# A change to a kernel

A Trainium2 kernel in Tile for eight cores. Each change is traced through the code before it is run; then its result is given, and at the end why.

## The inputs

From the reference program:

~~~python
D_MODEL = 2048
BATCH = 1
SEQ = 256
DEPTH = 2
RMS_EPS = 1e-6
GLA_WIDTH = D_MODEL // 2
GLA_HEADS = 4
GLA_KEY_WIDTH = GLA_WIDTH // 2
GLA_DK = GLA_KEY_WIDTH // GLA_HEADS
GLA_DV = GLA_WIDTH // GLA_HEADS
GLA_GATE_RANK = 16
GLA_GATE_TAU = 16.0
GLA_CHUNK = 64
GLA_SPLITS = (GLA_KEY_WIDTH, GLA_KEY_WIDTH, GLA_WIDTH, GLA_WIDTH, GLA_GATE_RANK)
GLA_COLS = sum(GLA_SPLITS)
RWKV_WIDTH = D_MODEL - GLA_WIDTH
RWKV_HEAD = 64
RWKV_HEADS = RWKV_WIDTH // RWKV_HEAD
RWKV_DECAY_LORA = max(32, int(round(1.8 * RWKV_WIDTH ** 0.5 / 32)) * 32)
RWKV_AAA_LORA = max(32, int(round(1.8 * RWKV_WIDTH ** 0.5 / 32)) * 32)
RWKV_GATE_LORA = max(32, int(round(0.6 * RWKV_WIDTH ** 0.8 / 32)) * 32)
RWKV_SPLITS = (RWKV_WIDTH, RWKV_WIDTH, RWKV_WIDTH, RWKV_DECAY_LORA, RWKV_AAA_LORA, RWKV_GATE_LORA)
RWKV_COLS = sum(RWKV_SPLITS)
RWKV_LN_EPS = RWKV_HEAD * 1e-5
MIX_IN_COLS = GLA_COLS + RWKV_COLS
MOBA_HEADS = 16
MOBA_HD = D_MODEL // MOBA_HEADS
MOBA_BLOCK = 256
~~~

The reference program's inputs, by name, type and shape, before any split over the cores:

~~~text
x: bfloat16 [1, 256, 2048]
norm_mix: bfloat16 [2, 2048]
norm_ffn: bfloat16 [2, 2048]
norm_final: bfloat16 [2048]
mix_in_w: bfloat16 [1, 2048, 6448]
gla_gate_w2: bfloat16 [1, 16, 512]
gla_gate_b: bfloat16 [1, 512]
gla_norm: bfloat16 [1, 256]
rwkv_mu: bfloat16 [1, 3360]
rwkv_w0: bfloat16 [1, 1024]
rwkv_w2: bfloat16 [1, 64, 1024]
rwkv_a0: bfloat16 [1, 1024]
rwkv_a2: bfloat16 [1, 64, 1024]
rwkv_g2: bfloat16 [1, 160, 1024]
rwkv_k_k: bfloat16 [1, 1024]
rwkv_k_a: bfloat16 [1, 1024]
rwkv_r_k: bfloat16 [1, 16, 64]
rwkv_ln_w: bfloat16 [1, 1024]
rwkv_ln_b: bfloat16 [1, 1024]
mix_out_w: bfloat16 [1, 2048, 2048]
attn_qkv_w: bfloat16 [1, 2048, 6144]
attn_out_w: bfloat16 [1, 2048, 2048]
ffn_gate_w: bfloat16 [2, 2048, 5632]
ffn_up_w: bfloat16 [2, 2048, 5632]
ffn_down_w: bfloat16 [2, 5632, 2048]
~~~

## The kernel

This version passes the check below. Parts that the changes do not touch are left out, as marked.

~~~python
import math
import numpy as np
from concourse import mybir
import concourse.bass as bass
AX = ("core_a", "core_b", "hbm")
BF = mybir.dt.bfloat16
F32 = mybir.dt.float32
U16 = mybir.dt.uint16
I32 = mybir.dt.int32
ACT = mybir.ActivationFunctionType
OP = mybir.AluOpType
XY = mybir.AxisListType
PE = mybir.EngineType.PE
G8 = [list(range(8))]
KAPPA = -0.6065306597126334
def input_shard_spec():
    col = (None, None, AX)
    return {
        "mix_in_w": col, "mix_out_w": col, "attn_out_w": col,
        "ffn_gate_w": col, "ffn_up_w": col, "ffn_down_w": (None, AX, None),
        "norm_ffn": (None, AX), "norm_final": (AX,),
        "rwkv_w0": (None, AX), "rwkv_a0": (None, AX), "rwkv_k_k": (None, AX), "rwkv_k_a": (None, AX),
        "rwkv_ln_w": (None, AX), "rwkv_ln_b": (None, AX), "rwkv_r_k": (None, AX, None),
        "rwkv_w2": col, "rwkv_a2": col, "rwkv_g2": col,
        "gla_gate_w2": (None, None, ("core_a", "core_b")), "gla_gate_b": (None, ("core_a", "core_b")),
        "gla_norm": (None, "hbm"),
    }
def const_tables():
    i = np.arange(128)
    eye = np.eye(128)
    st = (i[:, None] < i[None, :]).astype(np.float32)
    inc = (i[:, None] <= i[None, :]).astype(np.float32)
    lo = (i[:, None] > i[None, :]).astype(np.float32)
    def blk(b):
        return (i[:, None] // b == i[None, :] // b).astype(np.float32)
    lev = []
    for b in (8, 16, 32, 64):
        lev.append(blk(2 * b) * (1 - blk(b)) * st)
    cols = [eye, st, inc, st, inc, lo, blk(8)] + lev + [blk(64)]
    hm = np.stack([(i < 64), (i >= 64)], 1).astype(np.float32)
    ones = np.ones((128, 1), np.float32)
    cb = np.concatenate(cols + [hm, ones, ones], 1)
    t = i[:, None]
    s = np.arange(256)[None, :]
    D = (s - (t + 128)).astype(np.float32)
    M = np.where(D <= 0, 0.0, -1e30).astype(np.float32)
    cf = np.concatenate([np.minimum(D, 0.0), M, np.ones((128, 128), np.float32)], 1).astype(np.float32)
    sl = np.zeros((8, 2), np.float32)
    for c in range(8):
        for j in range(2):
            sl[c, j] = 2.0 ** (-8.0 * (2 * c + j + 1) / 16)
    return cb, cf, sl
C_I, C_M4, C_LO, C_B8, C_LEV, C_B64, C_HM, C_ONE = 0, 128, 640, 768, 896, 1408, 1536, 1538
def kernel(tc, ins, outs):
# ... lines 55 to 57 left out
    cb_d = nc.inline_tensor(cb_np.astype(ml_dtypes.bfloat16), name="ctab_bf")
    cf_d = nc.inline_tensor(cf_np, name="ctab_f32")
    sl_d = nc.inline_tensor(sl_np, name="ctab_slope")
    pid = nc.partition_id()
    V, S, T, GP = nc.vector, nc.scalar, nc.tensor, nc.gpsimd
    dma = nc.sync.dma_start
    NCB = cb_np.shape[1]
    with tc.sbuf_pool(name="wp", bufs=1) as wp, tc.sbuf_pool(name="sb", bufs=1) as sb, \
            tc.psum_pool(name="ps", bufs=8) as psp:
        def pt(name):
            return psp.tile([128, 512], F32, name=name, tag="b")
        def ptb(name):
            return psp.tile([128, 8, 128], BF, name=name, tag="b")
        def mm(out, lhsT, rhs, start=True, stop=True):
            T.matmul(out, lhsT, rhs, start=start, stop=stop)
        def rsqrt_mean(y, ss, n, eps, nm):
            t = sb.tile([128, 2], F32, name="nt_" + nm)
            V.tensor_scalar(t[:, 0:1], ss, 0.5 / n, 0.5 * eps, OP.mult, OP.add)
            V.tensor_scalar(y.bitcast(I32), t[:, 0:1].bitcast(I32), -0.5, 1597463007.0 - 2.0 ** 22, OP.mult, OP.add)
            for _ in range(2):
                V.scalar_tensor_tensor(t[:, 1:2], y, t[:, 0:1], y, OP.mult, OP.mult)
                V.scalar_tensor_tensor(y, t[:, 1:2], 1.5, y, OP.subtract, OP.mult)
        x_sb = sb.tile([128, 2, 2048], BF, name="x_sb", tag="t1")
        pr = sb.tile([35, 128], BF, name="pr")
        V.memset(pr[:], 0.0)
        dma(out=pr[0:16, :], in_=ins["norm_mix"][0, :].rearrange("(k p) -> k p", p=128))
        cb = sb.tile([128, NCB], BF, name="cb")
        dma(out=x_sb[:, 0, :], in_=ins["x"][0, 0:128, :])
        nc.scalar.dma_start(out=cb[:], in_=cb_d[:, :])
        wm = wp.tile([128, 16, 806], BF, name="wm", tag="w_a")
        for c in range(8):
            dma(out=wm[:, 2 * c:2 * c + 2, :], in_=ins["mix_in_w"][0, c * 256:(c + 1) * 256, :].rearrange("(k p) c -> p k c", p=128))
            if c == 1:
                dma(out=x_sb[:, 1, :], in_=ins["x"][0, 128:256, :])
        ident = cb[:, C_I:C_I + 128]
        q2 = nc.scalar.dma_start
        q2(out=pr[16:18, :], in_=ins["norm_mix"][1, bass.ds(pid * 256, 256)].rearrange("(k p) -> k p", p=128))
        q2(out=pr[18:22, :], in_=ins["norm_ffn"][:, :].rearrange("l (k p) -> (l k) p", p=128))
        q2(out=pr[22:25, :], in_=ins["rwkv_mu"][0, 0:3072].rearrange("(j c) -> j c", j=3)[:, bass.ds(pid * 128, 128)])
        q2(out=pr[25:27, :], in_=ins["rwkv_mu"][0, 3072:3328].rearrange("(k p) -> k p", p=128))
        q2(out=pr[27:28, :], in_=ins["rwkv_mu"][0:1, 3232:3360])
        for r_, nm in ((28, "rwkv_w0"), (29, "rwkv_a0"), (30, "rwkv_k_k"), (31, "rwkv_k_a"), (33, "gla_gate_b")):
            q2(out=pr[r_:r_ + 1, :], in_=ins[nm][0:1, :])
        q2(out=pr[32:33, :], in_=ins["rwkv_r_k"][0, :, :].rearrange("h n -> (h n)").unsqueeze(0))
        cf = sb.tile([128, 640], F32, name="cf")
        q2(out=cf[:], in_=cf_d[:, :])
        slo = sb.tile([128, 2], F32, name="slo")
        q2(out=slo[:], in_=sl_d[bass.ds(pid, 1), :].to_broadcast([128, 2]))
        fb = sb.tile([128, 640], BF, name="fb")
        q2(out=fb[:, 0:128], in_=ins["rwkv_ln_w"][0:1, :].to_broadcast([128, 128]))
        q2(out=fb[:, 128:256], in_=ins["rwkv_ln_b"][0:1, :].to_broadcast([128, 128]))
        q2(out=fb[:, 256:384], in_=ins["gla_norm"][0:1, :].to_broadcast([128, 128]))
        q2(out=fb[:, 384:640], in_=ins["norm_final"][:].unsqueeze(0).to_broadcast([128, 256]))
        lw2 = sb.tile([128, 5, 128], BF, name="lw2")
        GP.memset(lw2[:], 0.0)
        q2(out=lw2[0:64, 0, :], in_=ins["rwkv_w2"][0])
        q2(out=lw2[64:128, 1, :], in_=ins["rwkv_a2"][0])
        q2(out=lw2[:, 2, :], in_=ins["rwkv_g2"][0, 0:128, :])
        q2(out=lw2[96:128, 3, :], in_=ins["rwkv_g2"][0, 128:160, :])
        q2(out=lw2[0:16, 4, :], in_=ins["gla_gate_w2"][0])
        wmo = wp.tile([128, 16, 256], BF, name="wmo", tag="w_o")
        for c in range(2):
            dma(out=wmo[:, 8 * c:8 * c + 8, :], in_=ins["mix_out_w"][0, c * 1024:(c + 1) * 1024, :].rearrange("(k p) c -> p k c", p=128))
        wg, wu, wd = [None, None], [None, None], [None, None]
        def load_ffn(l):
            wg[l] = wp.tile([128, 16, 704], BF, name=f"wg{l}", tag="w_g")
            wu[l] = wp.tile([128, 16, 704], BF, name=f"wu{l}", tag="w_u")
            for c in range(8):
                dma(out=wg[l][:, 2 * c:2 * c + 2, :], in_=ins["ffn_gate_w"][l, c * 256:(c + 1) * 256, :].rearrange("(k p) c -> p k c", p=128))
                dma(out=wu[l][:, 2 * c:2 * c + 2, :], in_=ins["ffn_up_w"][l, c * 256:(c + 1) * 256, :].rearrange("(k p) c -> p k c", p=128))
            wd[l] = wp.tile([128, 6, 2048], BF, name=f"wd{l}", tag="w_a")
            for k in range(5):
                dma(out=wd[l][:, k, :], in_=ins["ffn_down_w"][l, k * 128:(k + 1) * 128, :])
            dma(out=wd[l][0:64, 5, :], in_=ins["ffn_down_w"][l, 640:704, :])
        load_ffn(0)
        psw = ptb("psw")
        T.transpose(psw[:, 0, 0:35], pr[:, :], ident[0:35, 0:35])
        pb = sb.tile([128, 35], BF, name="pb")
        V.tensor_copy(pb[:], psw[:, 0, 0:35])
        pf = sb.tile([128, 41], F32, name="pf")
# ... lines 138 to 143 left out
        rkb = sb.tile([128, 2], BF, name="rkb")
        V.tensor_scalar(rkb[:], cb[:, C_HM:C_HM + 2], pf[:, 32:33], None, OP.mult)
        bias = sb.tile([128, 2, 256], F32, name="bias")
        for j in range(2):
            V.scalar_tensor_tensor(bias[:, j, :], cf[:, 0:256], slo[:, j:j + 1], cf[:, 256:512], OP.mult, OP.add)
        ones_f = cf[:, 512:640]
        m4 = cb[:, C_M4:C_M4 + 512].bitcast(U16)
        mlo = cb[:, C_LO:C_LO + 128].bitcast(U16)
        minc = cb[:, C_M4 + 128:C_M4 + 256].bitcast(U16)
        one_b = cb[:, C_ONE:C_ONE + 1]
        hres = [sb.tile([128, 2, 128], F32, name=f"hres{h}") for h in range(2)]
        Pgb = wp.tile([128, 2, 8, 806], BF, name="Pgb", tag="w_p")
        Pg = [Pgb[:, h, :, :] for h in range(2)]
        xgb = sb.tile([128, 2, 16, 128], BF, name="xgb", tag="t2")
        sq = sb.tile([128, 2048], BF, name="sqx", tag="t3")
        def proj(h):
            xg = xgb[:, h, :, :]
            for c in range(2):
                p = ptb(f"xt{h}{c}")
                for k in range(8):
                    T.transpose(p[:, k, :], x_sb[:, h, (8 * c + k) * 128:(8 * c + k + 1) * 128], ident)
                V.tensor_tensor(xg[:, 8 * c:8 * c + 8, :], p[:], pb[:, 8 * c:8 * c + 8].unsqueeze(2).to_broadcast([128, 8, 128]), OP.mult)
            ss = sb.tile([128, 2], F32, name=f"ssx{h}")
            S.activation(sq[:], x_sb[:, h, :], ACT.Square, accum_out=ss[:, 0:1])
            rsqrt_mean(ss[:, 1:2], ss[:, 0:1], 2048, 1e-6, f"x{h}")
            p = ptb(f"xr{h}")
            for c in range(2):
                T.transpose(p[:, c, :], x_sb[:, h, bass.ds(pid * 256 + c * 128, 128)], ident)
            S.copy(hres[h][:], p[:, 0:2, :])
            pp = [pt(f"pp{h}{j}") for j in range(2)]
            for k in range(16):
                for j in range(2):
                    mm(pp[j][:, 0:403], xg[:, k, :], wm[:, k, j * 403:(j + 1) * 403], k == 0, k == 15)
            po = sb.tile([128, 806], BF, name=f"po{h}", tag=f"act{h}")
            S.activation(po[:, 0:403], pp[0][:, 0:403], ACT.Copy, scale=ss[:, 1:2])
            V.tensor_scalar(po[:, 403:806], pp[1][:, 0:403], ss[:, 1:2], None, OP.mult)
            with tc.collective(replica_groups=G8, shared_outs=[Pg[h]], sems=1, stream=f"s{h}") as cc:
                i = cc.remote_dma_broadcast_einops(Pg[h], po[:], remote_sem=cc.sems[0], repeat="R p f -> S p R f")
                cc.wait_inc(cc.sems[0], i, acquire=[Pg[h]])
        proj(0)
        proj(1)
        stA = {}
        trw = [sb.tile([128, 6, 132], BF, name=f"trw{h}") for h in range(2)]
        V.memset(trw[0][:, :, 0:1], 0.0)
        attm = sb.tile([128, 128], BF, name="attm")
        sc4 = [sb.tile([128, 4, 128], BF, name=f"sc4{j}") for j in range(2)]
        nlo = sb.tile([128, 2, 128], BF, name="nlo")
        GP.memset(attm[:], 0.0)
        GP.memset(nlo[:], 0.0)
        for j in range(2):
            GP.memset(sc4[j][:], 0.0)
        CS = sb.tile([128, 129], F32, name="CS")
        V.memset(CS[:, 0:1], 0.0)
        def mixer(h, oT):
            P = Pg[h].rearrange("p r f -> p (r f)")
            def w(shape, dt, nm):
                return sb.tile(shape, dt, name=f"{nm}")
            pg = ptb(f"pgla{h}")
            hd = pid // 2
            T.transpose(pg[:, 0, :], P[:, bass.ds(hd * 128, 128)], ident)
            T.transpose(pg[:, 1, :], P[:, bass.ds(hd * 128 + 512, 128)], ident)
            T.transpose(pg[0:16, 2, :], P[:, 3072:3088], ident)
            pr_ = ptb(f"prw{h}")
            for j in range(3):
                T.transpose(pr_[:, j, :], P[:, bass.ds(pid * 128 + 3088 + 1024 * j, 128)], ident)
            T.transpose(pr_[:, 3, :], P[:, 6160:6288], ident)
            T.transpose(pr_[:, 4, :], P[:, 6288:6416], ident)
            T.transpose(pr_[:, 5, :], P[:, 6320:6448], ident)
            tr = trw[h]
            V.tensor_copy(tr[:, 3:6, 1:129], pr_[:, 3:6, :])
# ... lines 214 to 241 left out
            V.tensor_tensor(gq[:], gq[:], fb[:, 256:384], OP.mult)
            V.tensor_tensor_scan(CS[:, 1:129], ones_f, sa[:, 0, :], 0.0, OP.mult, OP.add)
            km = w([128, 2], F32, "km")
            V.tensor_scalar(km[:, 0:1], CS[:, 64:65], -KAPPA, None, OP.mult)
            V.tensor_scalar(km[:, 1:2], CS[:, 64:65], KAPPA, None, OP.mult)
            E1 = w([128, 129], F32, "E1")
            E2 = w([128, 128], F32, "E2")
            S.activation(E1[:], CS[:], ACT.Exp, scale=KAPPA, bias=km[:, 0:1])
            S.activation(E2[:], CS[:, 1:129], ACT.Exp, scale=-KAPPA, bias=km[:, 1:2])
            kkr = w([128, 128], F32, "kkr")
            V.tensor_scalar(kkr[:], lr[:, 1, :], pf[:, 30:31], None, OP.mult)
            sqk = w([128, 128], BF, "sqk")
            S.activation(sqk[:], kkr[:], ACT.Square)
            pk = pt(f"pk{h}")
            mm(pk[:, 0:128], cb[:, C_B64:C_B64 + 128], sqk[:])
# ... lines 257 to 276 left out
            for j in range(2):
# ... lines 278 to 282 left out
                mm(pj[:, 0:128], rk[q, 0, :], bt[q, :])
                V.copy_predicated(sc4[j][:].rearrange("p a t -> p (a t)"), m4, psc[:])
                V.copy_predicated(nlo[:, j, :], mlo, pj[:, 0:128])
            b8 = cb[:, C_B8:C_B8 + 128]
            nd = w([128, 2, 2, 128], BF, "nd")
# ... lines 288 to 294 left out
            p1 = w([128, 2, 2, 128], BF, "p1")
            V.tensor_tensor(p1[:], nd[:], ident.unsqueeze(1).unsqueeze(1).to_broadcast([128, 2, 2, 128]), OP.add)
            pa = pt(f"pa{h}")
            pav = pa[:].rearrange("p (j a t) -> p j a t", j=2, a=2)
# ... lines 299 to 322 left out
            for l in range(4):
# ... lines 324 to 326 left out
                X = w([128, 2, 128], BF, "X")
# ... lines 328 to 335 left out
                if l < 3:
                    V.tensor_tensor(dn[:], pyv[:], d[:], OP.add)
                else:
                    V.tensor_tensor(dn[:, :, 1, :], pyv[:, :, 1, :], d[:, :, 1, :], OP.add)
                d = dn
            pv = ptb(f"pv{h}")
            T.transpose(pv[:, 0, :], lr[:, 2, :], ident)
            if h == 0:
                T.transpose(pv[:, 1, :], kt[:], ident)
                T.transpose(pv[:, 2, :], bt[:], ident)
            nv = 3 if h == 0 else 1
            vt = w([128, 3, 128], BF, f"vt{h}")
            S.copy(vt[:, 0:nv, :], pv[:, 0:nv, :])
            s0 = None
            if h == 1:
                s0 = w([128, 128], BF, "s0")
                em = w([128, 1], F32, "em")
                S.activation(em[:], CS[:, 64:65], ACT.Exp, scale=KAPPA)
                V.tensor_scalar(s0[:], stA["rw"][:], em[:], None, OP.mult)
            prh = pt(f"prh{h}")
            with tc.manual_schedule(engines={PE}):
                if h == 1:
                    mm(prh[:, 0:128], rk[:, 0, :], s0[:], True, False)
                for j in range(2):
                    v_ = slice(64 * j, 64 * j + 64)
                    mm(prh[:, v_], sc4[j][:, 0, :], vt[:, 0, v_], h == 0, h == 0 or j == 1)
            rhs = w([128, 128], BF, "rhs")
            S.copy(rhs[:], prh[:, 0:128])
# ... lines 364 to 367 left out
            U = w([128, 128], BF, "U")
            S.copy(U[:], pu[:, 0:128])
            pY = pt(f"pY{h}")
            with tc.manual_schedule(engines={PE}):
                if h == 1:
                    mm(pY[:, 0:128], rk[:, 1, :], s0[:], True, False)
                for j in range(2):
                    v_ = slice(64 * j, 64 * j + 64)
                    mm(pY[:, v_], sc4[j][:, 1, :], vt[:, 0, v_], h == 0, False)
                    mm(pY[:, v_], sc4[j][:, 3, :], U[:, v_], False, h == 0 or j == 1)
            if h == 0:
                pS = pt("pS")
                mm(pS[:, 0:128], vt[:, 1, :], vt[:, 0, :], True, False)
                mm(pS[:, 0:128], vt[:, 2, :], U[:], False, True)
                srw = w([128, 128], F32, "srw")
                V.scalar_tensor_tensor(srw[:], pS[:, 0:128], E1[:, 128:129], cb[:, C_B64:C_B64 + 128], OP.mult, OP.mult)
                stA["rw"] = srw
            pG = pt(f"pG{h}")
            mm(pG[:, 0:128], sgb[:, 0, :], lw2[:, 2, :], True, False)
# ... lines 387 to 390 left out
            BB = w([128, 128], F32, "BB")
            LG = w([128, 128], F32, "LG")
# ... lines 393 to 424 left out
            gc = w([128, 128], F32, "gc")
            V.tensor_tensor_scan(gc[:], ones_f, la[:], 0.0, OP.mult, OP.add)
            gm = w([128, 2], F32, "gm")
            V.tensor_scalar(gm[:, 0:1], gc[:, 63:64], -1.0 / 16, None, OP.mult)
# ... lines 429 to 437 left out
            mm(pat[:, 0:128], ktl[:], qt[:])
            V.copy_predicated(attm[:], minc, pat[:, 0:128])
            Vg = P[:, bass.ds(hd * 256 + 1024, 256)]
            po_ = pt(f"pog{h}")
            with tc.manual_schedule(engines={PE}):
                mm(po_[:, 0:256], attm[:], Vg, True, h == 0)
                if h == 1:
                    gs0 = w([128, 256], BF, "gs0")
# ... lines 446 to 449 left out
            if h == 0:
                pkt = ptb("pkt")
                T.transpose(pkt[:, 0, :], ktl[:], ident)
                ktm = w([128, 128], BF, "ktm")
                S.copy(ktm[:], pkt[:, 0, :])
                pSg = pt("pSg")
                mm(pSg[:, 0:256], ktm[:], Vg)
                sgl = w([128, 256], F32, "sgl")
                V.tensor_scalar(sgl[:], pSg[:, 0:256], gE[:, 0, 127:128], None, OP.mult)
                stA["gl"] = sgl
            osq = w([128, 256], BF, "osq")
            sso = w([128, 2], F32, "sso")
            osb = w([128, 256], F32, "osb")
            S.copy(osb[:], po_[:, 0:256])
            S.activation(osq[:], osb[:], ACT.Square, accum_out=sso[:, 0:1])
            S.activation(sso[:, 1:2], sso[:, 0:1], ACT.Ln, scale=1.0 / 256, bias=pf[:, 39:40])
            S.activation(sso[:, 1:2], sso[:, 1:2], ACT.Exp, scale=-0.5)
            V.scalar_tensor_tensor(oc[:, 0, :], osb[:, bass.ds((pid % 2) * 128, 128)], sso[:, 1:2], gq[:], OP.mult, OP.mult)
            pot = ptb(f"pot{h}")
            for c in range(2):
                T.transpose(pot[:, c, :], oc[:, c, :], ident)
            S.copy(oT[:], pot[:, 0:2, :])
        def gather(h, dst, src):
            with tc.collective(replica_groups=G8, shared_outs=[dst], sems=1, stream=f"s{h}") as cc:
                i = cc.remote_dma_broadcast_einops(dst, src, remote_sem=cc.sems[0], repeat="R p f -> S p R f")
                cc.wait_inc(cc.sems[0], i, acquire=[dst])
        def a2a(h, dst, src):
            with tc.collective(replica_groups=G8, shared_outs=[dst], sems=1, stream=f"s{h}") as cc:
                i = cc.remote_dma_broadcast_einops(dst, src, remote_sem=cc.sems[0], rearrange="R p S f -> S p R f")
                cc.wait_inc(cc.sems[0], i, acquire=[dst])
        oTt = [sb.tile([128, 2, 128], BF, name=f"oT{h}") for h in range(2)]
        oAllb = sb.tile([128, 2, 8, 256], BF, name="oAllb", tag="t2")
        oAll = [oAllb[:, h, :, :] for h in range(2)]
        pay = [sb.tile([128, 258], BF, name=f"pay{h}") for h in range(2)]
        hAll = [sb.tile([128, 8, 258], BF, name=f"hAll{h}") for h in range(2)]
        ztb = sb.tile([128, 2, 8, 256], BF, name="ztb", tag="t3")
        zrb = sb.tile([128, 2, 8, 256], BF, name="zrb", tag="t1")
        zt = [ztb[:, h, :, :] for h in range(2)]
        zr = [zrb[:, h, :, :] for h in range(2)]
        def hi_lo(h, ss):
            V.tensor_copy(pay[h][:, 256:257], ss)
            V.tensor_tensor(pay[h][:, 257:258], ss, pay[h][:, 256:257], OP.subtract)
        def send_h(h, gcol):
            sqh = sb.tile([128, 2, 128], BF, name=f"sqh{h}", tag=f"sqh{h}")
            for c in range(2):
                V.tensor_scalar(pay[h][:, c * 128:(c + 1) * 128], hres[h][:, c, :], pf[:, gcol + c:gcol + c + 1], None, OP.mult)
            S.activation(sqh[:], hres[h][:], ACT.Square)
            pss = pt(f"pss{h}")
            with tc.manual_schedule(engines={PE}):
                for c in range(2):
                    mm(pss[:, 0:1], sqh[:, c, :], one_b, c == 0, c == 1)
            hi_lo(h, pss[:, 0:1])
            gather(h, hAll[h][:], pay[h][:])
        def out_proj(h, wo, mixer_order):
            gather(h, oAll[h], oTt[h][:].rearrange("p c t -> p (c t)"))
            for c in range(2):
                p = pt(f"pop{h}{c}")
                n = 0
                with tc.manual_schedule(engines={PE}):
                    for R in range(8):
                        for cc_ in range(2):
                            kt_ = cc_ * 8 + R if mixer_order else 2 * R + cc_
                            mm(p[:, 0:128], wo[:, kt_, c * 128:(c + 1) * 128], oAll[h][:, R, cc_ * 128:(cc_ + 1) * 128], n == 0, n == 15)
                            n += 1
                V.tensor_tensor(hres[h][:, c, :], p[:, 0:128], hres[h][:, c, :], OP.add)
        def rstd(h):
            r = sb.tile([128, 2], F32, name=f"r{h}")
            V.reduce_sum(r[:, 0:1], hAll[h][:, :, 256:258], axis=XY.XY)
            rsqrt_mean(r[:, 1:2], r[:, 0:1], 2048, 1e-6, f"r{h}")
            return r
        def ffn(h, l):
            r = rstd(h)
            act = sb.tile([128, 704], BF, name=f"act{h}", tag=f"act{h}")
            sgt = sb.tile([128, 704], BF, name="sgt")
            for j in range(2):
                pgt = pt(f"pgt{h}")
                pup = pt(f"pup{h}")
                js = slice(j * 352, (j + 1) * 352)
                with tc.manual_schedule(engines={PE}):
                    for k in range(16):
                        xT = hAll[h][:, k // 2, (k % 2) * 128:(k % 2) * 128 + 128]
                        mm(pgt[:, 0:352], xT, wg[l][:, k, js], k == 0, k == 15)
                        mm(pup[:, 0:352], xT, wu[l][:, k, js], k == 0, k == 15)
                S.activation(sgt[:, js], pgt[:, 0:352], ACT.Silu, scale=r[:, 1:2])
                V.scalar_tensor_tensor(act[:, js], pup[:, 0:352], r[:, 1:2], sgt[:, js], OP.mult, OP.mult)
            pat_ = ptb(f"pact{h}")
            aT = sb.tile([128, 6, 128], BF, name=f"aT{h}")
            for k in range(6):
                n = 128 if k < 5 else 64
                T.transpose(pat_[0:n, k, :], act[:, k * 128:k * 128 + n], ident)
            S.copy(aT[:, 0:5, :], pat_[:, 0:5, :])
            V.tensor_copy(aT[0:64, 5, :], pat_[0:64, 5, :])
            zv = zt[h].rearrange("p s f -> p (s f)")
            for q in range(4):
                p = pt(f"pdn{h}{q}")
                with tc.manual_schedule(engines={PE}):
                    if l == 0:
                        for c in range(4):
                            for k in range(6):
                                n = 128 if k < 5 else 64
                                mm(p[:, c * 128:(c + 1) * 128], wd[l][0:n, k, (4 * q + c) * 128:(4 * q + c + 1) * 128], aT[0:n, k, :], k == 0, k == 5)
                    else:
                        for k in range(6):
                            n = 128 if k < 5 else 64
                            mm(p[:], aT[0:n, k, :], wd[l][0:n, k, q * 512:(q + 1) * 512], k == 0, k == 5)
                if q % 2 == 0:
                    S.copy(zv[:, q * 512:(q + 1) * 512], p[:])
                else:
                    V.tensor_copy(zv[:, q * 512:(q + 1) * 512], p[:])
            a2a(h, zr[h], zt[h])
            ph = pt(f"ph{h}")
            with tc.manual_schedule(engines={PE}):
                for R in range(8):
                    mm(ph[:, 0:256], ident, zr[h][:, R, :], R == 0, R == 7)
            return ph
        kT = sb.tile([128, 2, 256], BF, name="kT")
        vT = [sb.tile([128, 256], BF, name=f"vT{h}") for h in range(2)]
        def attn(h):
            r = rstd(h)
            pqk, pvv = pt(f"pqk{h}"), pt(f"pvv{h}")
            with tc.manual_schedule(engines={PE}):
                for k in range(16):
                    xT = hAll[h][:, k // 2, (k % 2) * 128:(k % 2) * 128 + 128]
                    mm(pqk[:], xT, wqkv[:, k, 0:2, :].rearrange("p a c -> p (a c)"), k == 0, k == 15)
                    mm(pvv[:, 0:256], xT, wqkv[:, k, 2, :], k == 0, k == 15)
            qk = sb.tile([128, 512], BF, name="qk")
            V.tensor_scalar(qk[:], pqk[:], r[:, 1:2], None, OP.mult)
            S.activation(vT[h][:], pvv[:, 0:256], ACT.Copy, scale=r[:, 1:2])
            pq = ptb(f"pqT{h}")
            for j in range(4):
                T.transpose(pq[:, j, :], qk[:, j * 128:(j + 1) * 128], ident)
            qT = sb.tile([128, 2, 128], BF, name="qT")
            S.copy(qT[:], pq[:, 0:2, :])
            V.tensor_copy(kT[:, :, h * 128:(h + 1) * 128], pq[:, 2:4, :])
            nk = 128 * (h + 1)
            pl = pt(f"pl{h}")
            plv = pl[:].rearrange("p (j s) -> p j s", j=2)
            for j in range(2):
                mm(plv[:, j, 0:nk], qT[:, j, :], kT[:, j, 0:nk])
            lg = sb.tile([128, 2, 256], F32, name="lg")
            V.scalar_tensor_tensor(lg[:, :, 0:nk], plv[:, :, 0:nk], 128 ** -0.5, bias[:, :, 256 - nk:256], OP.mult, OP.add)
            mx = sb.tile([128, 2], F32, name="mx")
            V.reduce_max(mx[:], lg[:, :, 0:nk], axis=XY.X)
            V.tensor_scalar(mx[:], mx[:], -1.0, None, OP.mult)
            pe_ = sb.tile([128, 2, 256], BF, name="pe_")
            sm = sb.tile([128, 2], F32, name="sm")
            for j in range(2):
                S.activation(pe_[:, j, 0:nk], lg[:, j, 0:nk], ACT.Exp, bias=mx[:, j:j + 1], accum_out=sm[:, j:j + 1])
            V.reciprocal(sm[:], sm[:])
            for j in range(2):
                V.tensor_scalar(pe_[:, j, 0:nk], pe_[:, j, 0:nk], sm[:, j:j + 1], None, OP.mult)
            ppt = ptb(f"ppt{h}")
            for j in range(2):
                for b in range(h + 1):
                    T.transpose(ppt[:, j * 2 + b, :], pe_[:, j, b * 128:(b + 1) * 128], ident)
            pT = sb.tile([128, 4, 128], BF, name="pT")
            if h == 1:
                V.tensor_copy(pT[:], ppt[:, 0:4, :])
            else:
                for j in range(2):
                    V.tensor_copy(pT[:, 2 * j, :], ppt[:, 2 * j, :])
            po = pt(f"poa{h}")
            with tc.manual_schedule(engines={PE}):
                for j in range(2):
                    for b in range(h + 1):
                        mm(po[:, j * 128:(j + 1) * 128], vT[b][:, j * 128:(j + 1) * 128], pT[:, j * 2 + b, :], b == 0, b == h)
            S.copy(oTt[h][:], po[:, 0:256].rearrange("p (c t) -> p c t", c=2))
        def add_res(h, ph):
            V.tensor_tensor(hres[h][:], ph[:, 0:256].rearrange("p (c t) -> p c t", c=2), hres[h][:], OP.add)
        def final(h, htok, ph):
            hf = sb.tile([128, 256], F32, name=f"hf{h}")
            V.tensor_tensor(hf[:], ph[:, 0:256], htok[:].rearrange("p c t -> p (c t)"), OP.add)
            sqf = sb.tile([128, 256], BF, name=f"sqf{h}", tag=f"sqh{h}")
            ssf = sb.tile([128, 1], F32, name=f"ssf{h}")
            S.activation(sqf[:], hf[:], ACT.Square, accum_out=ssf[:])
            V.tensor_tensor(pay[h][:, 0:256], hf[:], fb[:, 384:640], OP.mult)
            hi_lo(h, ssf[:])
            gather(h, hAll[h][:], pay[h][:])
            r = rstd(h)
            o = osb_
            S.activation(o[:, h, 0:1024].rearrange("p (r f) -> p r f", r=4), hAll[h][:, 0:4, 0:256], ACT.Copy, scale=r[:, 1:2])
            V.tensor_scalar(o[:, h, 1024:2048].rearrange("p (r f) -> p r f", r=4), hAll[h][:, 4:8, 0:256], r[:, 1:2], None, OP.mult)
            dma(out=outs[0][0, h * 128:(h + 1) * 128, 0:1024], in_=o[:, h, 0:1024])
            nc.scalar.dma_start(out=outs[0][0, h * 128:(h + 1) * 128, 1024:2048], in_=o[:, h, 1024:2048])
        def res_tok(h):
            p = pt(f"prt{h}")
            hb = sb.tile([128, 2, 128], F32, name=f"htok{h}")
            for c in range(2):
                T.transpose(p[:, c * 128:(c + 1) * 128], hres[h][:, c, :], idf)
            V.tensor_copy(hb[:], p[:, 0:256].rearrange("p (c t) -> p c t", c=2))
            return hb
        idf_t = sb.tile([128, 128], F32, name="idf")
        V.tensor_copy(idf_t[:], ident)
        idf = idf_t[:]
        for h in range(2):
            mixer(h, oTt[h])
            out_proj(h, wmo, True)
            send_h(h, 18)
        wqkv = wp.tile([128, 16, 3, 256], BF, name="wqkv", tag="w_p")
# ... lines 649 to 652 left out
        wao = wp.tile([128, 16, 256], BF, name="wao", tag="w_o")
        for c in range(2):
            dma(out=wao[:, 8 * c:8 * c + 8, :], in_=ins["attn_out_w"][0, c * 1024:(c + 1) * 1024, :].rearrange("(k p) c -> p k c", p=128))
        for h in range(2):
            ph = ffn(h, 0)
            add_res(h, ph)
            send_h(h, 16)
        load_ffn(1)
# ... lines 661 to 664 left out
        osb_ = sb.tile([128, 2, 2048], BF, name="o_sb", tag="t2")
        for h in range(2):
            ht = res_tok(h)
            ph = ffn(h, 1)
            final(h, ht, ph)
~~~

## The check

Each version is built for the chip and then run in the instruction-level simulator with its race detector on. The run must end, and the outputs must be finite and agree with the reference within bounds. A version can fail by a data race, a semaphore race, a deadlock, NaN or inf, wrong values, a read of memory that it has not written, or a refusal by the build. The simulator fills memory that was never written with NaN and refuses most reads of bytes that still belong to an earlier tile. Tile gives a tile its slot at its first write; tiles of one tag take their slots in the order in which the code first writes them, while other ready work may be reordered; a deadlock over slots is found when the kernel is built.

## Change 1, to the kernel above

~~~diff
--- before.py
+++ after.py
@@ -63,11 +63,24 @@
     dma = nc.sync.dma_start
     NCB = cb_np.shape[1]
     with tc.sbuf_pool(name="wp", bufs=1) as wp, tc.sbuf_pool(name="sb", bufs=1) as sb, \
-            tc.psum_pool(name="ps", bufs=8) as psp:
+            tc.sbuf_pool(name="mx0", bufs=1) as mx0, tc.sbuf_pool(name="mx1", bufs=1) as mx1, \
+            tc.psum_pool(name="ps", bufs=4) as psp:
+        half = [0]
+        bump = {}
+        def ov(h, region, shape, dt, name):
+            n = int(np.prod(shape[1:])) * (4 if dt == F32 else 2)
+            o = bump.get((h, region), 0)
+            bump[(h, region)] = o + (n + 31) // 32 * 32
+            return (mx0, mx1)[h].tile(shape, dt, name=name, offset=o)
+        later_tiles = {}
+        def lt(h, shape, dt, name):
+            if (h, name) not in later_tiles:
+                later_tiles[(h, name)] = ov(h, "l", shape, dt, f"{name}_l{h}")
+            return later_tiles[(h, name)]
         def pt(name):
-            return psp.tile([128, 512], F32, name=name, tag="b")
+            return psp.tile([128, 512], F32, name=name, tag=f"b{half[0]}")
         def ptb(name):
-            return psp.tile([128, 8, 128], BF, name=name, tag="b")
+            return psp.tile([128, 8, 128], BF, name=name, tag=f"b{half[0]}")
         def mm(out, lhsT, rhs, start=True, stop=True):
             T.matmul(out, lhsT, rhs, start=start, stop=stop)
         def rsqrt_mean(y, ss, n, eps, nm):
@@ -99,8 +112,10 @@
         for r_, nm in ((28, "rwkv_w0"), (29, "rwkv_a0"), (30, "rwkv_k_k"), (31, "rwkv_k_a"), (33, "gla_gate_b")):
             q2(out=pr[r_:r_ + 1, :], in_=ins[nm][0:1, :])
         q2(out=pr[32:33, :], in_=ins["rwkv_r_k"][0, :, :].rearrange("h n -> (h n)").unsqueeze(0))
-        cf = sb.tile([128, 640], F32, name="cf")
-        q2(out=cf[:], in_=cf_d[:, :])
+        cf = mx1.tile([128, 512], F32, name="cf", offset=0)
+        q2(out=cf[:], in_=cf_d[:, 0:512])
+        ones_t = sb.tile([128, 128], F32, name="ones_t")
+        V.memset(ones_t[:], 1.0)
         slo = sb.tile([128, 2], F32, name="slo")
         q2(out=slo[:], in_=sl_d[bass.ds(pid, 1), :].to_broadcast([128, 2]))
         fb = sb.tile([128, 640], BF, name="fb")
@@ -146,7 +161,7 @@
         bias = sb.tile([128, 2, 256], F32, name="bias")
         for j in range(2):
             V.scalar_tensor_tensor(bias[:, j, :], cf[:, 0:256], slo[:, j:j + 1], cf[:, 256:512], OP.mult, OP.add)
-        ones_f = cf[:, 512:640]
+        ones_f = ones_t[:]
         m4 = cb[:, C_M4:C_M4 + 512].bitcast(U16)
         mlo = cb[:, C_LO:C_LO + 128].bitcast(U16)
         minc = cb[:, C_M4 + 128:C_M4 + 256].bitcast(U16)
@@ -155,8 +170,8 @@
         Pgb = wp.tile([128, 2, 8, 806], BF, name="Pgb", tag="w_p")
         Pg = [Pgb[:, h, :, :] for h in range(2)]
         xgb = sb.tile([128, 2, 16, 128], BF, name="xgb", tag="t2")
-        sq = sb.tile([128, 2048], BF, name="sqx", tag="t3")
         def proj(h):
+            half[0] = h
             xg = xgb[:, h, :, :]
             for c in range(2):
                 p = ptb(f"xt{h}{c}")
@@ -164,6 +179,7 @@
                     T.transpose(p[:, k, :], x_sb[:, h, (8 * c + k) * 128:(8 * c + k + 1) * 128], ident)
                 V.tensor_tensor(xg[:, 8 * c:8 * c + 8, :], p[:], pb[:, 8 * c:8 * c + 8].unsqueeze(2).to_broadcast([128, 8, 128]), OP.mult)
             ss = sb.tile([128, 2], F32, name=f"ssx{h}")
+            sq = (mx0, mx1)[h].tile([128, 2048], BF, name=f"sqx{h}", offset=2048)
             S.activation(sq[:], x_sb[:, h, :], ACT.Square, accum_out=ss[:, 0:1])
             rsqrt_mean(ss[:, 1:2], ss[:, 0:1], 2048, 1e-6, f"x{h}")
             p = ptb(f"xr{h}")
@@ -174,7 +190,7 @@
             for k in range(16):
                 for j in range(2):
                     mm(pp[j][:, 0:403], xg[:, k, :], wm[:, k, j * 403:(j + 1) * 403], k == 0, k == 15)
-            po = sb.tile([128, 806], BF, name=f"po{h}", tag=f"act{h}")
+            po = (mx0, mx1)[h].tile([128, 806], BF, name=f"po{h}", offset=6144)
             S.activation(po[:, 0:403], pp[0][:, 0:403], ACT.Copy, scale=ss[:, 1:2])
             V.tensor_scalar(po[:, 403:806], pp[1][:, 0:403], ss[:, 1:2], None, OP.mult)
             with tc.collective(replica_groups=G8, shared_outs=[Pg[h]], sems=1, stream=f"s{h}") as cc:
@@ -185,19 +201,22 @@
         stA = {}
         trw = [sb.tile([128, 6, 132], BF, name=f"trw{h}") for h in range(2)]
         V.memset(trw[0][:, :, 0:1], 0.0)
-        attm = sb.tile([128, 128], BF, name="attm")
-        sc4 = [sb.tile([128, 4, 128], BF, name=f"sc4{j}") for j in range(2)]
-        nlo = sb.tile([128, 2, 128], BF, name="nlo")
-        GP.memset(attm[:], 0.0)
-        GP.memset(nlo[:], 0.0)
-        for j in range(2):
-            GP.memset(sc4[j][:], 0.0)
-        CS = sb.tile([128, 129], F32, name="CS")
-        V.memset(CS[:, 0:1], 0.0)
+        attm_ = [sb.tile([128, 128], BF, name=f"attm{h}") for h in range(2)]
+        sc4_ = [[sb.tile([128, 4, 128], BF, name=f"sc4{h}{j}") for j in range(2)] for h in range(2)]
+        nlo_ = [sb.tile([128, 2, 128], BF, name=f"nlo{h}") for h in range(2)]
+        CS_ = [sb.tile([128, 129], F32, name=f"CS{h}") for h in range(2)]
+        for h in range(2):
+            GP.memset(attm_[h][:], 0.0)
+            GP.memset(nlo_[h][:], 0.0)
+            for j in range(2):
+                GP.memset(sc4_[h][j][:], 0.0)
+            V.memset(CS_[h][:, 0:1], 0.0)
         def mixer(h, oT):
+            half[0] = h
             P = Pg[h].rearrange("p r f -> p (r f)")
+            attm, sc4, nlo, CS = attm_[h], sc4_[h], nlo_[h], CS_[h]
             def w(shape, dt, nm):
-                return sb.tile(shape, dt, name=f"{nm}")
+                return ov(h, "m", shape, dt, f"{nm}_{h}")
             pg = ptb(f"pgla{h}")
             hd = pid // 2
             T.transpose(pg[:, 0, :], P[:, bass.ds(hd * 128, 128)], ident)
@@ -379,7 +398,7 @@
                 pS = pt("pS")
                 mm(pS[:, 0:128], vt[:, 1, :], vt[:, 0, :], True, False)
                 mm(pS[:, 0:128], vt[:, 2, :], U[:], False, True)
-                srw = w([128, 128], F32, "srw")
+                srw = sb.tile([128, 128], F32, name="srw")
                 V.scalar_tensor_tensor(srw[:], pS[:, 0:128], E1[:, 128:129], cb[:, C_B64:C_B64 + 128], OP.mult, OP.mult)
                 stA["rw"] = srw
             pG = pt(f"pG{h}")
@@ -454,7 +473,7 @@
                 S.copy(ktm[:], pkt[:, 0, :])
                 pSg = pt("pSg")
                 mm(pSg[:, 0:256], ktm[:], Vg)
-                sgl = w([128, 256], F32, "sgl")
+                sgl = sb.tile([128, 256], F32, name="sgl")
                 V.tensor_scalar(sgl[:], pSg[:, 0:256], gE[:, 0, 127:128], None, OP.mult)
                 stA["gl"] = sgl
             osq = w([128, 256], BF, "osq")
@@ -481,26 +500,28 @@
         oAllb = sb.tile([128, 2, 8, 256], BF, name="oAllb", tag="t2")
         oAll = [oAllb[:, h, :, :] for h in range(2)]
         pay = [sb.tile([128, 258], BF, name=f"pay{h}") for h in range(2)]
-        hAll = [sb.tile([128, 8, 258], BF, name=f"hAll{h}") for h in range(2)]
-        ztb = sb.tile([128, 2, 8, 256], BF, name="ztb", tag="t3")
+        hAll = [lt(h, [128, 8, 258], BF, "hAll") for h in range(2)]
         zrb = sb.tile([128, 2, 8, 256], BF, name="zrb", tag="t1")
-        zt = [ztb[:, h, :, :] for h in range(2)]
+        zt_ = [lt(h, [128, 8, 256], BF, "zt") for h in range(2)]
+        zt = [zt_[h][:] for h in range(2)]
         zr = [zrb[:, h, :, :] for h in range(2)]
         def hi_lo(h, ss):
             V.tensor_copy(pay[h][:, 256:257], ss)
             V.tensor_tensor(pay[h][:, 257:258], ss, pay[h][:, 256:257], OP.subtract)
         def send_h(h, gcol):
-            sqh = sb.tile([128, 2, 128], BF, name=f"sqh{h}", tag=f"sqh{h}")
+            half[0] = h
+            sqh = lt(h, [128, 256], BF, "sqh")
             for c in range(2):
                 V.tensor_scalar(pay[h][:, c * 128:(c + 1) * 128], hres[h][:, c, :], pf[:, gcol + c:gcol + c + 1], None, OP.mult)
-            S.activation(sqh[:], hres[h][:], ACT.Square)
+            S.activation(sqh[:], hres[h][:].rearrange("p c t -> p (c t)"), ACT.Square)
             pss = pt(f"pss{h}")
             with tc.manual_schedule(engines={PE}):
                 for c in range(2):
-                    mm(pss[:, 0:1], sqh[:, c, :], one_b, c == 0, c == 1)
+                    mm(pss[:, 0:1], sqh[:, c * 128:(c + 1) * 128], one_b, c == 0, c == 1)
             hi_lo(h, pss[:, 0:1])
             gather(h, hAll[h][:], pay[h][:])
         def out_proj(h, wo, mixer_order):
+            half[0] = h
             gather(h, oAll[h], oTt[h][:].rearrange("p c t -> p (c t)"))
             for c in range(2):
                 p = pt(f"pop{h}{c}")
@@ -513,14 +534,16 @@
                             n += 1
                 V.tensor_tensor(hres[h][:, c, :], p[:, 0:128], hres[h][:, c, :], OP.add)
         def rstd(h):
+            half[0] = h
             r = sb.tile([128, 2], F32, name=f"r{h}")
             V.reduce_sum(r[:, 0:1], hAll[h][:, :, 256:258], axis=XY.XY)
             rsqrt_mean(r[:, 1:2], r[:, 0:1], 2048, 1e-6, f"r{h}")
             return r
         def ffn(h, l):
+            half[0] = h
             r = rstd(h)
-            act = sb.tile([128, 704], BF, name=f"act{h}", tag=f"act{h}")
-            sgt = sb.tile([128, 704], BF, name="sgt")
+            act = lt(h, [128, 704], BF, "act")
+            sgt = lt(h, [128, 704], BF, "sgt")
             for j in range(2):
                 pgt = pt(f"pgt{h}")
                 pup = pt(f"pup{h}")
@@ -533,7 +556,7 @@
                 S.activation(sgt[:, js], pgt[:, 0:352], ACT.Silu, scale=r[:, 1:2])
                 V.scalar_tensor_tensor(act[:, js], pup[:, 0:352], r[:, 1:2], sgt[:, js], OP.mult, OP.mult)
             pat_ = ptb(f"pact{h}")
-            aT = sb.tile([128, 6, 128], BF, name=f"aT{h}")
+            aT = lt(h, [128, 6, 128], BF, "aT")
             for k in range(6):
                 n = 128 if k < 5 else 64
                 T.transpose(pat_[0:n, k, :], act[:, k * 128:k * 128 + n], ident)
@@ -543,15 +566,9 @@
             for q in range(4):
                 p = pt(f"pdn{h}{q}")
                 with tc.manual_schedule(engines={PE}):
-                    if l == 0:
-                        for c in range(4):
-                            for k in range(6):
-                                n = 128 if k < 5 else 64
-                                mm(p[:, c * 128:(c + 1) * 128], wd[l][0:n, k, (4 * q + c) * 128:(4 * q + c + 1) * 128], aT[0:n, k, :], k == 0, k == 5)
-                    else:
-                        for k in range(6):
-                            n = 128 if k < 5 else 64
-                            mm(p[:], aT[0:n, k, :], wd[l][0:n, k, q * 512:(q + 1) * 512], k == 0, k == 5)
+                    for k in range(6):
+                        n = 128 if k < 5 else 64
+                        mm(p[:], aT[0:n, k, :], wd[l][0:n, k, q * 512:(q + 1) * 512], k == 0, k == 5)
                 if q % 2 == 0:
                     S.copy(zv[:, q * 512:(q + 1) * 512], p[:])
                 else:
@@ -559,12 +576,18 @@
             a2a(h, zr[h], zt[h])
             ph = pt(f"ph{h}")
             with tc.manual_schedule(engines={PE}):
-                for R in range(8):
-                    mm(ph[:, 0:256], ident, zr[h][:, R, :], R == 0, R == 7)
+                if l == 0:
+                    for c in range(2):
+                        for R in range(8):
+                            mm(ph[:, c * 128:(c + 1) * 128], zr[h][:, R, c * 128:(c + 1) * 128], ident, R == 0, R == 7)
+                else:
+                    for R in range(8):
+                        mm(ph[:, 0:256], ident, zr[h][:, R, :], R == 0, R == 7)
             return ph
         kT = sb.tile([128, 2, 256], BF, name="kT")
         vT = [sb.tile([128, 256], BF, name=f"vT{h}") for h in range(2)]
         def attn(h):
+            half[0] = h
             r = rstd(h)
             pqk, pvv = pt(f"pqk{h}"), pt(f"pvv{h}")
             with tc.manual_schedule(engines={PE}):
@@ -572,13 +595,13 @@
                     xT = hAll[h][:, k // 2, (k % 2) * 128:(k % 2) * 128 + 128]
                     mm(pqk[:], xT, wqkv[:, k, 0:2, :].rearrange("p a c -> p (a c)"), k == 0, k == 15)
                     mm(pvv[:, 0:256], xT, wqkv[:, k, 2, :], k == 0, k == 15)
-            qk = sb.tile([128, 512], BF, name="qk")
+            qk = lt(h, [128, 512], BF, "qk")
             V.tensor_scalar(qk[:], pqk[:], r[:, 1:2], None, OP.mult)
             S.activation(vT[h][:], pvv[:, 0:256], ACT.Copy, scale=r[:, 1:2])
             pq = ptb(f"pqT{h}")
             for j in range(4):
                 T.transpose(pq[:, j, :], qk[:, j * 128:(j + 1) * 128], ident)
-            qT = sb.tile([128, 2, 128], BF, name="qT")
+            qT = lt(h, [128, 2, 128], BF, "qT")
             S.copy(qT[:], pq[:, 0:2, :])
             V.tensor_copy(kT[:, :, h * 128:(h + 1) * 128], pq[:, 2:4, :])
             nk = 128 * (h + 1)
@@ -586,13 +609,13 @@
             plv = pl[:].rearrange("p (j s) -> p j s", j=2)
             for j in range(2):
                 mm(plv[:, j, 0:nk], qT[:, j, :], kT[:, j, 0:nk])
-            lg = sb.tile([128, 2, 256], F32, name="lg")
+            lg = lt(h, [128, 2, 256], F32, "lg")
             V.scalar_tensor_tensor(lg[:, :, 0:nk], plv[:, :, 0:nk], 128 ** -0.5, bias[:, :, 256 - nk:256], OP.mult, OP.add)
-            mx = sb.tile([128, 2], F32, name="mx")
+            mx = lt(h, [128, 2], F32, "mx")
             V.reduce_max(mx[:], lg[:, :, 0:nk], axis=XY.X)
             V.tensor_scalar(mx[:], mx[:], -1.0, None, OP.mult)
-            pe_ = sb.tile([128, 2, 256], BF, name="pe_")
-            sm = sb.tile([128, 2], F32, name="sm")
+            pe_ = lt(h, [128, 2, 256], BF, "pe_")
+            sm = lt(h, [128, 2], F32, "sm")
             for j in range(2):
                 S.activation(pe_[:, j, 0:nk], lg[:, j, 0:nk], ACT.Exp, bias=mx[:, j:j + 1], accum_out=sm[:, j:j + 1])
             V.reciprocal(sm[:], sm[:])
@@ -602,7 +625,7 @@
             for j in range(2):
                 for b in range(h + 1):
                     T.transpose(ppt[:, j * 2 + b, :], pe_[:, j, b * 128:(b + 1) * 128], ident)
-            pT = sb.tile([128, 4, 128], BF, name="pT")
+            pT = lt(h, [128, 4, 128], BF, "pT")
             if h == 1:
                 V.tensor_copy(pT[:], ppt[:, 0:4, :])
             else:
@@ -617,9 +640,10 @@
         def add_res(h, ph):
             V.tensor_tensor(hres[h][:], ph[:, 0:256].rearrange("p (c t) -> p c t", c=2), hres[h][:], OP.add)
         def final(h, htok, ph):
-            hf = sb.tile([128, 256], F32, name=f"hf{h}")
+            half[0] = h
+            hf = lt(h, [128, 256], F32, "hf")
             V.tensor_tensor(hf[:], ph[:, 0:256], htok[:].rearrange("p c t -> p (c t)"), OP.add)
-            sqf = sb.tile([128, 256], BF, name=f"sqf{h}", tag=f"sqh{h}")
+            sqf = lt(h, [128, 256], BF, "sqh")
             ssf = sb.tile([128, 1], F32, name=f"ssf{h}")
             S.activation(sqf[:], hf[:], ACT.Square, accum_out=ssf[:])
             V.tensor_tensor(pay[h][:, 0:256], hf[:], fb[:, 384:640], OP.mult)
@@ -632,15 +656,16 @@
             dma(out=outs[0][0, h * 128:(h + 1) * 128, 0:1024], in_=o[:, h, 0:1024])
             nc.scalar.dma_start(out=outs[0][0, h * 128:(h + 1) * 128, 1024:2048], in_=o[:, h, 1024:2048])
         def res_tok(h):
+            half[0] = h
+            idf_t = lt(h, [128, 128], F32, "idf")
+            V.tensor_copy(idf_t[:], ident)
+            idf = idf_t[:]
             p = pt(f"prt{h}")
-            hb = sb.tile([128, 2, 128], F32, name=f"htok{h}")
+            hb = lt(h, [128, 2, 128], F32, "htok")
             for c in range(2):
                 T.transpose(p[:, c * 128:(c + 1) * 128], hres[h][:, c, :], idf)
             V.tensor_copy(hb[:], p[:, 0:256].rearrange("p (c t) -> p c t", c=2))
             return hb
-        idf_t = sb.tile([128, 128], F32, name="idf")
-        V.tensor_copy(idf_t[:], ident)
-        idf = idf_t[:]
         for h in range(2):
             mixer(h, oTt[h])
             out_proj(h, wmo, True)
~~~

### Trace

1. The hunks in order.
 a. Pools `mx0`, `mx1` are added. `ov` hands out byte offsets from a bump counter per (half, region), regions "m" and "l" both starting at 0. `lt` caches one tile per (half, name). PSUM becomes `bufs=4` under tags `b0`/`b1`.
 b. `cf` becomes 512 F32 columns in `mx1` at offset 0; `ones_t` is memset in `sb`.
 c. `sq` moves to offset 2048 of `mx0`/`mx1`, `po` to 6144.
 d. `attm`, `sc4`, `nlo`, `CS` become one set per half; `w` becomes `ov(h, "m", ...)`; `srw`, `sgl` go to `sb`.
 e. `hAll`, `zt`, `sqh`, `act`, `sgt`, `aT` and the attention tiles become `lt` tiles.
 f. `ffn(·, 0)` computes the down projection token-major, and `ph` is transposed while it is summed.
 g. `hf`, `htok` and `idf` become `lt` tiles. The copy `V.tensor_copy(idf_t[:], ident)` moves into `res_tok`, once per half.

2. PSUM count. Two tags of 4 one-bank tiles give 8 banks, the total of PSUM. `half[0]` is set at the head of `proj`, `mixer`, `send_h`, `out_proj`, `rstd`, `ffn`, `attn`, `final` and `res_tok`. `psw` is made with `half[0] == 0`. In `ffn` the order is pgt, pup, pgt, pup, pact, four pdn, ph; each is drained by `S` or `V` without needing a later bank of that tag. In `mixer` several users of PSUM tiles are left out (lines 214 to 241, 257 to 276, 299 to 322), so four slots cannot be fully counted there.

3. `ffn`, l = 0 values. `p[:]` is now `aT.T @ wd`: 128 tokens by 512 features, q = 0..3. Destination S of the all-to-all owns features 256S..256S+255, that is q = S // 2, matching `zv[:, q*512:(q+1)*512]` viewed as 8 by 256. Then `mm(ph[:, c*128:(c+1)*128], zr[h][:, R, c*128:(c+1)*128], ident, ...)` gives zr.T @ I: features on partitions, tokens on columns, summed over R = 0..7. `add_res` views `ph` as (c, t), which is `hres`. The start at c = 1 clears the bank's written bits after c = 0 has had its last matmul. The Trainium skill's PSUM page says this clears bits and not data, so c = 0 stays. Values hold.

4. Constants and early tiles. `ones_t` is memset before the scans. `cf` occupies 0..2047 of `mx1`, and `bias` reads columns 0..511 only. `sq` takes 2048 + 4096 = 6144 and `po` 6144 + 1612 = 7756, so the three do not overlap. `CS_[h][:, 0:1]`, `attm_`, `nlo_` and `sc4_` are initialised for both halves. `trw` is unchanged. Half 1 reads `stA["rw"]` and `stA["gl"]`, which now live in `sb`, so they survive half 0's overlay. These close.

5. `sqh` is now [128, 256]; the square flattens `hres` to 256 columns, the two matmuls read 0..127 and 128..255, and `final` reuses the shape. `hAll` of 8·258·2 = 4128 bytes overlays mixer tiles, and remote cores write it. Its `tc.collective(... shared_outs=[dst])` covers the new overlay if readiness follows the tile's slot; collectives have ready signals that peers wait for. The first `hAll` gather follows data from the half's own `oT`. No fault is shown there.

6. Offsets in "l" for one half, in order of the `lt` calls: hAll 0..4128, zt to 8224, sqh to 8736, act to 10144, sgt to 11552, aT to 13088. Attention adds qk to 14112, qT to 14624, lg to 16672, mx to 16704, pe_ to 17728, sm to 17760, pT to 18784. Then idf takes 18784..19296, htok to 20320, hf to 21344. The attention calls sit in lines left out, but `attn` is defined and the residual chain needs it before `res_tok`.

7. How far does "m" reach? Printed `w` tiles of half 0: km 32, E1 544, E2 512, kkr 512, sqk 256, nd 1024, p1 1024, four X of 512 = 2048 (each call bumps anew), vt 768, rhs 256, U 256, BB 512, LG 512, gc 512, gm 32, ktm 256, osq 512, sso 32, osb 1024. The sum is 10624 bytes. Allocations left out include `dn`, indexed as [128, 2, 2, 128] over four levels; at 1024 each in BF that is 4096, giving 14720. The first `d` of that shape brings 15744. Also unprinted are lr (at least three planes), sa, gq, oc, rk, kt, bt, la, ktl, qt, gE and sgb. At 256 to 1024 each these add at least about 5 to 6 KB, so at least near 21000. So "m" very probably covers 18784..19296. The exact tile cannot be named from the printed lines.

8. Question: can an "l" tile be written before an "m" tile that overlaps it? For zt, act, sgt, aT, qk, qT, lg, pe_, pT, htok and hf the first write reads data descended from the same half's mixer, so it cannot run early. `sqh` reads `hres` after `out_proj`, likewise.

9. `idf` is different. Its only input is `ident = cb[:, C_I:C_I + 128]`, loaded by an early DMA. `V.tensor_copy(idf_t[:], ident)` is therefore ready as soon as `cb` lands, while VectorE is still waiting for `x`, `mix_in_w` or the projection's collective. Its place late in the code gives it low priority, but a ready instruction may fill an idle engine. No control block holds it in `res_tok`, which is a plain Python function. The ordering of first writes holds within one tag, and `idf_l0` shares no name or tag with the "m" tiles.

10. Trip for half 0 if it goes early: the slot 18784..19296 of `mx0` is free, since only sq and po live there, ending at 7756. idf takes it. Its readers are `T.transpose(p[:, c*128:(c+1)*128], hres[h][:, c, :], idf)` in `res_tok(0)`, the last loop of the kernel. These read `hres[0]` after mixer, `out_proj`, FFN 0 and attention. The overlapping mixer tile cannot get its bytes until idf is released; idf cannot be released until that mixer tile has been used. That is a cycle. The same holds for half 1 in `mx1`. In the version before, `idf` had its own bytes in `sb`, so an early copy did no harm.

11. Space: `wp` holds 25792 (w_a) + 8192 + 2·22528 + 25792 (w_p) = 104832. The `sb` tiles are around 42 KB. Against these and the two overlays stand about 212992 bytes usable by the SBUF page. The exact total cannot be formed; no overflow is indicated. Repeated names such as `X_0` at four offsets rest on builder behaviour not shown.

12. Weighing. The algebra, the constants and the state carried between halves all hold. The riskiest item is `idf`: a first write with no data dependency, placed over bytes that the mixer needs earlier in time but later in the schedule. It depends on "m" reaching past 18784, which the sum supports without proving, and on the scheduler filling an idle VectorE. The forecast is a deadlock over slots, found at the build.

Verdict before the run: it deadlocks (chance of passing: 27 in 100).

### Result

The version passed the check.

## Why change 1 passed

A near version deadlocked:

~~~text
concourse.bass_interp.DeadlockException: Deadlock detected!
Tile fk_0_459 (needed by I-460, InstTensorScalarPtr from kernel.py::282) is waiting for a slot of tag 'offset=7744 bytes=512 bufs=1 align_bytes=32' of pool 'mx0' (bufs=1); live tiles on the bytes of that tag's free slots: idf_l0_398.
Tile rk_0_462 (needed by I-464, InstTensorTensor from kernel.py::286) is waiting for a slot of tag 'offset=8256 bytes=512 bufs=1 align_bytes=32' of pool 'mx0' (bufs=1); live tiles on the bytes of that tag's free slots: idf_l0_398.
Tile wqkv_1075 (needed by I-1076, InstDMACopy from kernel.py::676) is waiting for a slot of tag 'w_p' of pool 'wp' (bufs=1); all of that tag's slots are held by Pgb_208.
[cut]
~~~

From that version to this one:

~~~diff
--- before.py
+++ after.py
@@ -658,4 +658,7 @@
         def res_tok(h):
             half[0] = h
+            idf_t = lt(h, [128, 128], F32, "idf")
+            V.tensor_copy(idf_t[:], ident)
+            idf = idf_t[:]
             p = pt(f"prt{h}")
             hb = lt(h, [128, 2, 128], F32, "htok")
@@ -664,7 +667,4 @@
             V.tensor_copy(hb[:], p[:, 0:256].rearrange("p (c t) -> p c t", c=2))
             return hb
-        idf_t = lt(0, [128, 128], F32, "idf")
-        V.tensor_copy(idf_t[:], ident)
-        idf = idf_t[:]
         for h in range(2):
             mixer(h, oTt[h])
~~~

The easiest place to break was `idf`: its copy reads only `ident`, yet its bytes are handed out from offset 0 of the pool that the mixer tiles also fill from offset 0, and its last readers are the transposes in `res_tok`. A tile holds its bytes from first write to last use.

The near version made `lt(0, [128, 128], F32, "idf")` and copied into it ahead of `mixer(h, oTt[h])`. There `lt` had handed out only `hAll` (4128 bytes) and `zt` (4096) for half 0, so `idf` held bytes 8224 to 8736. `fk_0` (7744 to 8256) and `rk_0` (from 8256) overlap it, and the message names `idf_l0_398` as the live tile on both. The mixer waited for `idf`, and `idf` waited for `res_tok`, which needs the mixer. `wqkv` behind `Pgb` is likely a consequence, since the mixer reads `Pgb`.

In this version `V.tensor_copy(idf_t[:], ident)` stands inside `res_tok`, after every mixer tile's first write in code order, with one copy per half. The pass shows that the built schedule closed no such cycle. The late code position kept the copy behind every mixer tile on its bytes: of overlapping tiles placed by offset, Tile keeps the first writes in program order, each waiting for the last use of the tiles written earlier on its bytes. The deciding rule, that live tiles on the bytes block a slot, comes from the message.

On a chip. No chip run of this version is shown, and a pass in the simulator leaves that open.

The trace in hindsight. Step 9 went wrong. It named the right tile and saw that `V.tensor_copy(idf_t[:], ident)` has no late input, but then took "a ready instruction may fill an idle engine" as enough for an early slot. A reordering that Tile does not make among overlapping tiles placed by offset became a forecast. The printed position, inside `res_tok` and called after both `mixer` calls, puts the copy behind all mixer writes in code order, and step 9 itself granted it low priority. Step 8 is right for the mixer tiles that lead to `oT` but too broad as a rule: in half 0 `ktm` feeds only `sgl`, which half 1 reads, so data dependence alone does not place it before half 0's late tiles. Step 10 correctly describes the cycle that follows once `idf` is first; the near run met it at other bytes.

The sums in steps 6 and 7 recount correctly: 18784 for `idf` and 10624 for the listed mixer tiles. The overlap also likely exists: after `rk_0` ends at 8768, the mixer tiles printed later add 8768 more, reaching 17536 before `dn` and the other unlisted ones. So the pass likely rests on order, not on disjoint bytes. Step 5 leaves the overlay under remote writes conditional; the simulator run reported no race there.

To carry over. When a constant is moved into memory overlaid by byte offset, compare the code position of its first write with the tiles under it and of its last reader with theirs: written ahead of them and last read by work that needs them, it closes a slot cycle. A copy that is merely ready early, but stands later in the code, waits for the last use of the tiles under it and does not take their bytes first.
